# A change to a kernel

A Trainium2 kernel in raw Bass. Each change is traced through the code before it is run; then its result is given, and at the end why.

## The inputs

From the reference program:

~~~python
D_MODEL = 1024
BATCH = 1
SEQ = 256
DEPTH = 2
DEC_BATCH = 1
DEC_SEQ = 64
PAST_LEN = 512
CHUNK = 64
N_MLSTM_LAYERS = (DEPTH + 1) // 2
N_POOL_LAYERS = DEPTH // 2
MLSTM_HEADS = 4
MLSTM_HEAD_DIM = D_MODEL // MLSTM_HEADS
POOL_WINDOWS = (2, 4, 8, 16)
POOL_GROUP = D_MODEL // len(POOL_WINDOWS)
POOL_STATE = max(POOL_WINDOWS) - 1
N_MEM = 256
XATTN_HEADS = 4
XATTN_HEAD_DIM = D_MODEL // XATTN_HEADS
PEER_HEADS = 8
PEER_N_KEYS = 128
PEER_EXPERTS = PEER_N_KEYS * PEER_N_KEYS
PEER_QUERY_DIM = 256
PEER_HALF = PEER_QUERY_DIM // 2
PEER_TOPK = 16
PEER_BLOCK = 256
EPS = 1e-6
kernel_name = "streaming_mlstm_pool_peer_step"
F32 = jnp.float32
_drawn_inputs = setup_inputs
def setup_inputs(seed: int = 0) -> dict:
    key = jax.random.key(seed)
    ks = iter(jax.random.split(key, 40))
    D, H, dh = D_MODEL, MLSTM_HEADS, MLSTM_HEAD_DIM
    def nrm(shape, scale=1.0):
        return jax.random.normal(next(ks), shape, F32) * scale
    def gain(shape):
        return 1.0 + 0.02 * jax.random.normal(next(ks), shape, F32)
    return {
        "x_prompt": nrm((BATCH, SEQ, D)),
        "x_sample": nrm((DEC_BATCH, DEC_SEQ, D)),
        "state_mlstm_C": nrm((N_MLSTM_LAYERS, DEC_BATCH, H, dh, dh), 0.1),
        "state_mlstm_n": nrm((N_MLSTM_LAYERS, DEC_BATCH, H, dh), 0.1),
        "state_mlstm_m": nrm((N_MLSTM_LAYERS, DEC_BATCH, H)),
        "state_pool": nrm((N_POOL_LAYERS, DEC_BATCH, POOL_STATE, D)),
        "cache_mem_k": nrm((DEPTH, DEC_BATCH, N_MEM, XATTN_HEADS, XATTN_HEAD_DIM)),
        "cache_mem_v": nrm((DEPTH, DEC_BATCH, N_MEM, XATTN_HEADS, XATTN_HEAD_DIM)),
        "mem_prompt": nrm((BATCH, N_MEM, D)),
        "g_mix": gain((DEPTH, D)),
        "w_mlstm_in": nrm((N_MLSTM_LAYERS, D, 4 * D + 2 * H), D ** -0.5),
        "b_mlstm_i": nrm((N_MLSTM_LAYERS, H), 0.1),
        "b_mlstm_f": jnp.linspace(3.0, 6.0, H, dtype=F32)[None, :] + nrm((N_MLSTM_LAYERS, H), 0.1),
        "g_mlstm_head": gain((N_MLSTM_LAYERS, D)),
        "w_mlstm_out": nrm((N_MLSTM_LAYERS, D, D), D ** -0.5),
        "w_pool": nrm((N_POOL_LAYERS, len(POOL_WINDOWS), POOL_GROUP, POOL_GROUP), POOL_GROUP ** -0.5),
        "s_pool": gain((N_POOL_LAYERS, D)),
        "g_xattn": gain((DEPTH, D)),
        "g_mem": gain((DEPTH, D)),
        "w_xq": nrm((DEPTH, D, D), D ** -0.5),
        "w_xk": nrm((DEPTH, D, D), D ** -0.5),
        "w_xv": nrm((DEPTH, D, D), D ** -0.5),
        "w_xo": nrm((DEPTH, D, D), D ** -0.5),
        "g_ffn": gain((DEPTH, D)),
        "w_peer_q": nrm((DEPTH, D, PEER_HEADS * PEER_QUERY_DIM), D ** -0.5),
        "peer_keys": nrm((DEPTH, PEER_HEADS, 2, PEER_N_KEYS, PEER_HALF), PEER_HALF ** -0.5),
        "peer_u": nrm((DEPTH, PEER_EXPERTS, D), D ** -0.5),
        "peer_v": nrm((DEPTH, PEER_EXPERTS, D), PEER_HEADS ** -0.5),
        "g_final": gain((D,)),
    }
def setup_inputs(seed=0):
    import zlib
    import numpy as np
    out = dict(_drawn_inputs(seed))
    spreads = {}
    factors = {'s_pool': 2.821, 'g_xattn': 3.929, 'g_mem': 2.836, 'g_final': 2.733}
    for name, (base, spread) in spreads.items():
        noise = np.random.default_rng([zlib.crc32(name.encode()), seed]).standard_normal(out[name].shape)
        drawn = base * np.exp(spread * noise) if base else spread * noise
        out[name] = __import__('jax').numpy.asarray(drawn.astype(out[name].dtype))
    for name, factor in factors.items():
        out[name] = (out[name] * factor).astype(out[name].dtype)
    return out
~~~

## The kernel

This version passes the check below. Parts that the changes do not touch are left out, as marked.

~~~python
from contextlib import ExitStack
import numpy as np
import concourse.bass as bass
import concourse.mybir as mybir
F32, F32R, BF16, F16, U32 = mybir.dt.float32, mybir.dt.float32r, mybir.dt.bfloat16, mybir.dt.float16, mybir.dt.uint32
ALU, ACT, AX = mybir.AluOpType, mybir.ActivationFunctionType, mybir.AxisListType
P = 128
D = 1024
KD = D // P
TOK = 320
TILES = ((0, 128), (128, 128), (256, 64))
NP_ = 256
NS = 64
H = 4
DH = D // H
# ... lines 16 to 19 left out
NK = 128
TOPK = 16
NB = NK
AHEAD = 40
TURN_AT = 31
EXP_AT = 28
GB = 16
EARLY = AHEAD + GB
LATE = NB - EARLY
ROUNDS = LATE // 8
CATCH = EARLY // 8
# ... lines 31 to 34 left out
SLOTS = 8
SLOT_USES = [len(range(s, PICKS, SLOTS)) for s in range(SLOTS)]
STAGE_USES = [len(range(s, NGC, 3)) for s in range(3)]
GATE_UP = 32768.0
EPS = 1e-6
# ... lines 40 to 45 stand in the diff
    ("states", 8, 0), ("out", 6, 0),
    ("memT0", 4, 0), ("memk0", 4, 0), ("memv0", 4, 0), ("memkT0", 4, 0),
# ... lines 48 to 54 stand in the diff
    ("fold1", 2, 0),
]
DJ, AJ = {}, {}
_d = _a = 0
for _n, _dj, _aj in STAGES:
    DJ[_n], AJ[_n] = _d, _a
# ... lines 61 to 69 left out
FIRST_STEP, LAST_STEP = 12, 116
def steps_at(b):
    at = [min(PICKS, max(0, -(-PICKS * (n - FIRST_STEP) // (LAST_STEP - FIRST_STEP)))) for n in range(b, b + 2)]
    return range(*at)
GB_UBANKS = (2, 3)
DBANKS = (2, 3, 4, 5)
# ... lines 76 to 97 left out
    before = flat[flat.index((name, local)) - 1][0]
# ... lines 99 to 130 left out
def bands():
# ... lines 132 to 145 left out
        self.eng, self.sem, self.n, self.i, self.per, self.base = eng, sem, 0, None, 0, 0
# ... lines 147 to 170 left out
def build(nc, t_in, t_out):
    with ExitStack() as ctx:
        def sb(name, cols, dt=F32):
            return ctx.enter_context(nc.sbuf_tensor(name, [P, cols], dt))
        def sem(name):
            return ctx.enter_context(nc.semaphore(name))
# ... lines 177 to 188 left out
        small = sb("small", 64)
        arena = sb("arena", 23552)
        psum = ctx.enter_context(nc.psum_tensor("psum", [P, 8, 512], F32))
        def view(t, off, *dims):
            n = int(np.prod(dims))
            a = t[:, off:off + n]
            if len(dims) == 2:
                return a.rearrange("p (a b) -> p a b", b=dims[1])
            if len(dims) == 3:
                return a.rearrange("p (a b c) -> p a b c", b=dims[1], c=dims[2])
            if len(dims) == 4:
                return a.rearrange("p (a b c d) -> p a b c d", b=dims[1], c=dims[2], d=dims[3])
            return a
# ... lines 202 to 209 left out
        gain = view(gains, 0, 2, D)
# ... lines 211 to 216 left out
        eps_c, one_c = small[:, 15:16], small[:, 16:17]
# ... lines 218 to 241 left out
        R4 = view(arena, 13968, 6, TOK)
        wg = view(arena, 19112, KD, 2 * H)
# ... lines 244 to 253 left out
        mkT, mv_ = view(arena, 2560, KD, MEM), view(arena, 4608, 2, D)
        mk = view(arena, 6656, 2, D)
        skT, sv_ = view(arena, 8704, KD, MEM), view(arena, 10752, 2, D)
        probs = view(arena, 12800, H * 3, MEM)
        probsT = view(arena, 15872, 2, 2, TOK)
        memxs = [view(arena, at, 2, D) for at in (2560, 17152)]
# ... lines 260 to 266 stand in the diff
        cur, cur_s = view(arena, top0, 2, 2, NK), view(arena, top0 + 512, 2, NK)
        spare = view(arena, top0 + 768, 5, 2 * NK)
        v16, i16 = view(arena, top0 + 2048, 10, TOPK), view(arena, top0 + 2208, 10, TOPK).bitcast(U32)
        eq = arena[:, top0:top0 + 1024].bitcast(BF16).rearrange("p (q h k c) -> p q h k c", q=2, k=TOPK, c=TOPK)
        cand = view(arena, top0 + 2368, 5, TOPK * TOPK)
# ... lines 272 to 283 left out
        halves = arena[:, EARLY * NP_:EARLY * NP_ + 3 * 2 * 8 * P // 2].bitcast(F16).rearrange("p (b a t n) -> p b a t n", b=2, a=3, t=8)
# ... lines 285 to 296 left out
        x_loaded = [sem(f"x_loaded{t}") for t in range(3)]
        ident_loaded, tables_loaded, mix_loaded = sem("ident_loaded"), sem("tables_loaded"), sem("mix_loaded")
        w_loaded = [sem(f"w_loaded{s}") for s in range(2)]
        first_gain_loaded = sem("first_gain_loaded")
        gain_loaded = [sem(f"gain_loaded{s}") for s in range(2)]
        mem_loaded, cache_loaded, pool_loaded, prefix_loaded, keys_loaded = (
            sem(n) for n in ("mem_loaded", "cache_loaded", "pool_loaded", "prefix_loaded", "keys_loaded"))
        v_loaded = [sem(f"v_loaded{s}") for s in range(4)]
        g_loaded = [sem(f"g_loaded{s}") for s in range(3)]
        p_loaded = [sem(f"p_loaded{s}") for s in range(2)]
        g_stored = [sem(f"g_stored{s}") for s in range(3)]
        state_stored, mem_stored, pool_stored, y_stored = (
            sem(n) for n in ("state_stored", "mem_stored", "pool_stored", "y_stored"))
        d_filled, d_emptied, a_filled, a_emptied = (sem(n) for n in ("d_filled", "d_emptied", "a_filled", "a_emptied"))
        dve_step, dve_row_step, act_step = sem("dve_step"), sem("dve_row_step"), sem("act_step")
        init_done, std_ready, u_ready, mstd_ready, mu_ready = (
            sem(n) for n in ("init_done", "std_ready", "u_ready", "mstd_ready", "mu_ready"))
        gate_abs, gate_ln, gate_rows, m_ready, w_ready, mexp_ready = (
            sem(n) for n in ("gate_abs", "gate_ln", "gate_rows", "m_ready", "w_ready", "mexp_ready"))
        ws_arg, ws_ready, var_ready, sdev_ready, y_ready = (
            sem(n) for n in ("ws_arg", "ws_ready", "var_ready", "sdev_ready", "y_ready"))
        mx_ready, p_ready, pooled = (sem(n) for n in ("mx_ready", "p_ready", "pooled"))
        top_ready, exp_ready, picked_ready, oh_ready = (
            sem(n) for n in ("top_ready", "exp_ready", "picked_ready", "oh_ready"))
        w_hi_ready, w_lo_ready, quarter_used = (sem(n) for n in ("w_hi_ready", "w_lo_ready", "quarter_used"))
        vhi_ready, v_split, p_split, v_summed, acc_emptied, acc_copied = (
            sem(n) for n in ("vhi_ready", "v_split", "p_split", "v_summed", "acc_emptied", "acc_copied"))
        late_made, early_made, p_hi_ready, weighed_stored = (
            sem(n) for n in ("late_made", "early_made", "p_hi_ready", "weighed_stored"))
        acts_stored, idx_ready, rows_used = (sem(n) for n in ("acts_stored", "idx_ready", "rows_used"))
        acts_gathered = [sem(f"acts_gathered{g}") for g in range(4)]
        rows_gathered = [sem(f"rows_gathered{s}") for s in range(SLOTS)]
        turned_hi = sem("turned_hi")
        half_summed = sem("half_summed")
# ... lines 331 to 336 stand in the diff
        filled_sem = {"d": d_filled, "a": a_filled}
        def split_row(q, part):
            return w_pair[:, q // 2, part, (q % 2) * 2 * P:(q % 2 + 1) * 2 * P]
        def split_pair(q, part):
# ... lines 341 to 346 left out
        def p_block(b):
            return p_early[:, b, :] if b < EARLY else p_late[:, (b - EARLY) // 8 % 2, b % 8, :]
        def turned(stage, tiles):
            for k, (off, rows, q) in enumerate((off, rows, q) for off, rows in tiles for q in range(2)):
                n = DJ[stage] + k
                bank = psum[:, DBANKS[n % 4], :].rearrange("p (b c) -> p b c", c=P)[:, :, 0:rows]
# ... lines 353 to 356 left out
        def lower_group(eng, name, local, i):
            for q in range(4):
                raw, dst = chunk_quarter(name, local, i, q, 1)
                eng.wait_ge(w_hi_ready, i * 4 + (SPLIT[name, local][0] + q + 1))
                eng.tensor_tensor(dst, raw, chunk_quarter(name, local, i, q, 0)[1].bitcast(F32), ALU.subtract
                                  ).then_inc(w_lo_ready, 1)
        def quarter(block, m, q):
            return block[:, 2 * q:2 * q + 2, m * P:(m + 1) * P] if block.shape[-1] == 512 else block[:, m, 2 * q:2 * q + 2, :]
        def x_ready(norm, t):
# ... lines 366 to 372 stand in the diff
            return (acc_emptied, 4 * l + 2 * t + 2) if t < 2 else (d_emptied, DJ[f"fold{l}"] + 2)
        @block.sync
        def _(sp):
            for k, (off, rows) in enumerate(TILES):
                src = t_in["x_prompt"][0, off:off + rows] if k < 2 else t_in["x_sample"][0]
                sp.dma_start(x[0:rows, k, :], src).then_inc(x_loaded[k], 16)
                if k == 0:
                    sp.dma_start(gain[:, 0], t_in["gains"][0].partition_broadcast(P)).then_inc(first_gain_loaded, 16)
            flat = [(n, k) for n, cnt in WEIGHTS for k in range(cnt)]
            def chunk(stage, local, src):
                c = WC[stage] + local
                if c >= 2:
                    name, k = flat[c - 2]
                    sp.wait_ge(w_lo_ready, SPLIT[name, 0][0] + (16 * (k + 1) if name[0] != "U" else 8 * (k + 1)))
                    if name[0] == "U":
                        sp.wait_ge(v_split, NB * (int(name[1]) + 1))
                        sp.wait_ge(rows_used, PICKS * (int(name[1]) + 1))
                if c == 1:
                    sp.wait_ge(w_loaded[0], 16)
                sp.dma_start(W[c % 2], src).then_inc(w_loaded[c % 2], 16)
            def stage(name, src):
                for k in range(src.shape[0]):
                    chunk(name, k, src[k])
            stage("qk", t_in["w_qk"])
            stage("vo", t_in["w_vo"])
            stage("out", t_in["w_out"])
# ... lines 399 to 411 stand in the diff
                sp.dma_start(skT, t_in["cache_kT"][l].rearrange("(b p) m -> p b m", p=P)).then_inc(cache_loaded, 16)
                sp.dma_start(sv_, t_in["cache_v"][l].rearrange("(b p) d -> p b d", p=P)).then_inc(cache_loaded, 16)
                chunk(f"memk{l}", 1, t_in["w_xk"][l][1])
                stage(f"memv{l}", t_in["w_xv"][l])
                stage(f"xq{l}", t_in["w_xq"][l])
                stage(f"xo{l}", t_in["w_xo"][l])
                stage(f"pq{l}", t_in["w_pq"][l])
                U, V = t_in["peer_u"][l], t_in["peer_v"][l]
                for k in range(2):
                    sp.wait_ge(w_lo_ready, split_base(l, 4 * (3 + k)))
                    sp.dma_start(Ublk[k], U[k]).then_inc(w_loaded[k], 16)
                ubase = split_base(l, HP)
                with sp.Fori(0, (EARLY - 4) // 4) as i:
                    for s in range(2):
                        sp.wait_ge(w_lo_ready, i * 16 + (ubase + 8 * (s + 1)))
                        sp.dma_start(Ublk[s], U[i * 2 + (2 + s)]).then_inc(w_loaded[s], 16)
                def u_load(c):
                    sp.wait_ge(w_lo_ready, ubase + 8 * (c - 1))
                    sp.dma_start(Ublk[c % 2], U[c]).then_inc(w_loaded[c % 2], 16)
                def g_load(buffer, g):
                    sp.dma_start(g_ring[buffer], g_dram[l][:, :, g].rearrange("c j x -> j c x")).then_inc(g_loaded[buffer], 16)
# ... lines 433 to 439 left out
                for b in range(3):
                    sp.wait_ge(g_stored[b], 16 * STAGE_USES[b] * (l + 1))
                def v_load(b):
                    if b >= 4:
                        sp.wait_ge(v_split, NB * l + b - 3)
                    sp.dma_start(v_raw[b % 4], V[b // 2][:, b % 2]).then_inc(v_loaded[b % 4], 16)
# ... lines 446 to 454 left out
                for j in range(ROUNDS):
                    for q in range(4):
                        c = first + 2 + 4 * j + q
                        if first + 4 <= c < NB // 2:
                            u_load(c)
                        if q == 0 and 1 <= j < ROUNDS - 1:
                            sp.wait_ge(late_made, LATE * l + 8 * j)
                            g_load((j + 1) % 2, CATCH + j + 1)
                        if q == 2 and j + 1 < CATCH:
                            sp.wait_ge(early_made, EARLY * l + 8 * (j + 1))
# ... lines 465 to 470 stand in the diff
                            sp.wait_ge(late_made, LATE * (l + 1))
                            sp.wait_ge(weighed_stored, 16 * (LATE // 4) * (l + 1))
                        p_load((b - EARLY + 24) // 10)
                    if b >= EARLY + 12 and (b - EARLY) % 8 == 4 and k < ROUNDS:
                        sp.wait_ge(p_split, NB * l + EARLY + 8 * (k - 1))
                        p_load(k)
        @block.gpsimd
        def _(pool):
            pool.dma_start(ident, t_in["constants"][:, 0:P]).then_inc(ident_loaded, 16)
# ... lines 480 to 486 stand in the diff
            def lower_chunk(name, local, first=0):
                with pool.Fori(first, 4) as i:
                    lower_group(pool, name, local, i)
            lower_chunk("qk", 0)
            pool.dma_start(wg, t_in["w_gates"]).then_inc(mix_loaded, 16)
            pool.dma_start(b4[0:4, :], t_in["b_gates"]).then_inc(mix_loaded, 16)
            pool.wait_ge(init_done, 1)
            pool.dma_start(cst[:, P:], t_in["constants"][:, P:]).then_inc(tables_loaded, 16)
            pool.dma_start(m0c[:, 2, :], t_in["state_m"].partition_broadcast(P)).then_inc(mix_loaded, 16)
            lower_chunk("qk", 1)
            pool.dma_start(C_aug, t_in["state_Cn"].rearrange("(b p) e -> p b e", p=P)).then_inc(mix_loaded, 16)
# ... lines 498 to 510 left out
            for l in range(2):
                if l == 0:
                    gain_load(4)
                else:
                    pool.wait_ge(u_ready, 12)
                    pool.dma_start(t_out["pool_p"], u[P - POOLST:P, 1, :]).then_inc(pool_stored, 16)
                    pool.dma_start(t_out["pool_s"], u[NS - POOLST:NS, 2, :]).then_inc(pool_stored, 16)
# ... lines 518 to 527 left out
                pool.wait_ge(d_filled, DJ[f"sc{l}"] + 12)
                pool.dma_start(keysT, t_in["peer_keys"][l]).then_inc(keys_loaded, 16)
# ... lines 530 to 587 left out
            for place, t in enumerate(ORDER["final"]):
                off, rows = TILES[t]
                pool.wait_ge(u_ready, 18 + place + 1)
                dst = t_out["y_p"][off:off + rows] if t < 2 else t_out["y_s"]
# ... lines 592 to 597 left out
        def _(pe):
            def d_bank(n, i=None, per=0):
                if i is None:
                    if n >= 4:
                        pe.wait_ge(d_emptied, n - 3)
                else:
                    assert per % 4 == 0 and n >= 4
                    pe.wait_ge(d_emptied, i * per + (n - 3))
                return psum[:, DBANKS[n % 4], :]
# ... lines 607 to 626 left out
            def split_block(i, per, base, bank, filled=a_filled, quarters=range(4)):
                for q in quarters:
                    pe.wait_ge(w_lo_ready, at(i, 4 * per, base + q + 1))
                    for kk in range(2):
                        k = 2 * q + kk
                        hi, lo = split_pair(q, 0)[:, kk, :], split_pair(q, 1)[:, kk, :]
# ... lines 633 to 636 left out
            def feature_major(name, n_chunks):
                def pair(i):
# ... lines 639 to 645 left out
            def token_major(stage, name, local, tiles, bank_of=d_bank, filled=d_filled, jobs=DJ, base=0, folded=True):
                banks = [None] * len(tiles)
                for k in range(KD):
# ... lines 649 to 661 left out
                    for t, (off, rows) in enumerate(tiles):
                        hi = s_both[:, k, 0:NS] if rows == NS and folded else uT_hi[:, k, off:off + rows]
                        last = pe.matmul(banks[t][0:rows, :], hi, w_lo, start=False, stop=k == KD - 1,
                                         skip_group_check=True)
# ... lines 666 to 771 left out
            def memory(l):
# ... lines 773 to 780 left out
                for j in range(4):
# ... lines 782 to 786 left out
                    last.then_inc(d_filled, 1)
            def attend(l, norm):
# ... lines 789 to 792 left out
                for h in range(H):
                    pe.wait_ge(d_emptied, DJ[f"xq{l}"] + 2 * h + 2)
                    for t, (off, rows) in enumerate(TILES):
# ... lines 796 to 800 left out
                        last.then_inc(d_filled, 1)
                for n, h, k in av_order(l):
                    bank = d_bank(n)
                    if k < 2:
                        pe.wait_ge(p_ready, 12 * l + 3 * h + 3)
                        for t, (off, rows) in enumerate(TILES):
                            last = pe.transpose(bank[:, off:off + rows], probs[0:rows, 3 * h + t, k * P:(k + 1) * P],
                                                ident[0:rows, 0:rows])
                    else:
                        pe.wait_ge(d_emptied, av_pt_done(l, h))
                        c0 = (2 * h + k - 2) * P
                        for vv, a, z in ((mv_, 0, NP_), (sv_, NP_, TOK)):
                            for m in range(2):
                                last = pe.matmul(bank[:, a:z], vv[:, m, c0:c0 + P], probsT[:, h % 2, m, a:z],
                                                 start=m == 0, stop=m == 1)
                    last.then_inc(d_filled, 1)
# ... lines 817 to 822 stand in the diff
                ph, vh = phl[r % 3], vhl[r % 3]
                for t in range(2):
                    hi, lo = ph[:, t * P:(t + 1) * P], ph[:, NP_ + t * P:NP_ + (t + 1) * P]
                    for lhs, part in ((hi, 0), (hi, 1), (lo, 0)):
                        for n in range(2):
                            last = pe.matmul(psum[:, 2 + 2 * t + n, :], lhs, vh[:, part, n * 512:(n + 1) * 512],
# ... lines 829 to 834 stand in the diff
                pe.wait_ge(d_emptied, DJ[f"fn{l}"] + 6)
                pe.wait_ge(keys_loaded, 16 * (l + 1))
                for i in range(2):
                    for kind, m in PQ_ORDER:
                        if kind == "q":
                            split_block(i, 8, split_base(l, m), a_bank(AJ[f"pq{l}"] + m, i, 8))
                        else:
                            pe.wait_ge(a_emptied, i * 8 + (AJ[f"pq{l}"] + m + 1))
                            bank = d_bank(DJ[f"pq{l}"] + m, i, 8)
                            for t, (off, rows) in enumerate(TILES):
# ... lines 845 to 847 left out
                            last.then_inc(d_filled, 1)
# ... lines 849 to 854 left out
                for t, (off, rows) in enumerate(TILES[:2]):
# ... lines 856 to 859 left out
                    last.then_inc(d_filled, 1)
# ... lines 861 to 881 left out
                for n in range(4):
                    last = pe.matmul(psum[:, 2 + n, :], phl[0][:, 0:P], vhl[0][:, 0, 0:512], start=True, stop=False,
                                     skip_group_check=True)
                last.then_inc(v_summed, 2)
                with pe.Fori(0, LATE // 4) as i:
                    for r in range(4):
                        split_block(i, 4, split_base(l, HP + EARLY + r), a_bank(AJ[f"ur{l}"] + r, i, 4))
# ... lines 889 to 892 left out
                for n in range(2):
                    pe.wait_ge(acc_copied, 2 * l + n + 1)
                    pe.matmul(psum[0:NS, n, :], fold, acc_tmp[:, n, :], start=True, stop=True).then_inc(d_filled, 1)
                for b in range(120, NB):
                    v_block(l, b // 6, b % 6, b == NB - 1)
# ... lines 898 to 920 stand in the diff
        @block.scalar
        def _(act):
            step = Chain(act, act_step)
            def row_stats(norm, t):
                rows = TILES[t][1]
                sm, v = x_ready(norm, t)
                act.wait_ge(sm, v)
                step(act.activation(u[0:rows, t, :], x[0:rows, t, :], ACT.Square, accum_out=ss[0:rows, t:t + 1]))
                act.activation(std[0:rows, t:t + 1], ss[0:rows, t:t + 1], ACT.Sqrt, bias=eps_c[0:rows, :], scale=1.0 / D
                               ).then_inc(std_ready, 1)
            def norm_stats(norm):
                act.activation(small[:, 54:55], one_c, ACT.Sqrt)
                for t in ORDER[norm]:
                    row_stats(norm, t)
            def copy_transposes(stage, tiles):
                for n, before, bank, hi, lo in turned(stage, tiles):
                    act.wait_ge(d_filled, n + 1)
                    act.activation(hi, bank, ACT.Copy).then_inc(turned_hi, 1)
            def mem_stats(l):
# ... lines 940 to 949 stand in the diff
            def upper_chunk(name, local, part, behind=None):
                base, used, prev = SPLIT[name, local]
                after_rows = prev is not None and follows_rows(name, local)
                def group(i):
                    for q in range(4):
# ... lines 955 to 967 left out
                        raw, dst = chunk_quarter(name, local, i, q, 0)
                        act.activation(dst, raw, ACT.Copy).then_inc(w_hi_ready, 1)
# ... lines 970 to 1067 left out
            def peer(l):
# ... lines 1069 to 1156 left out
                def p_high(b):
                    if b < EARLY:
                        act.wait_ge(early_made, EARLY * l + b + 1)
# ... lines 1160 to 1162 left out
                    act.wait_ge(v_summed, (NB + 2) * l + max(b, 2))
                    act.activation(phl[b % 3][:, 0:NP_], p_block(b), ACT.Copy).then_inc(p_hi_ready, 1)
                def vhi(b):
                    act.wait_ge(v_loaded[b % 4], 16 * (NB // 4 * l + b // 4 + 1))
                    act.wait_ge(v_summed, (NB + 2) * l + max(b, 2))
                    act.activation(vhl[b % 3][:, 0, :], v_raw[b % 4], ACT.Copy).then_inc(vhi_ready, 1)
                def late_round(i, last=False):
                    for r in range(8):
# ... lines 1171 to 1179 left out
                        if r % 4 == 0:
                            act.wait_ge(acts_stored, i * 32 + 16 * (first_group + EARLY // 4 + group - 1))
                            if not (isinstance(i, int) and i == 0):
                                act.wait_ge(weighed_stored, i * 32 + 16 * (LATE // 4 * l + group - 1))
                        act.activation(s_act[:, buffer, r % 4, :], psum[:, ABANKS[n % 4], 0:TOK], ACT.Gelu).then_inc(a_emptied, 1)
                        if isinstance(i, int) and i == 0 and r == 0:
                            store_samples(EARLY // 4 - 1, 1, AJ[f"gb{l}"] + 5 * (GB - 1) + U_JOB + 1)
# ... lines 1187 to 1193 left out
                for b in range(1, NB):
                    p_high(b)
                    if b + 1 < NB:
                        vhi(b + 1)
            mem_stats(0)
            upper_chunk("out", 0, 1)
# ... lines 1200 to 1206 stand in the diff
                norm_stats(f"fn{l}")
                peer(l)
            norm_stats("final")
        @block.vector
        def _(dve):
            step = Chain(dve, dve_step)
            row_step = Chain(dve, dve_row_step)
            def full(n, i=None, per=0):
                dve.wait_ge(d_filled, n + 1 if i is None else i * per + (n + 1))
                return psum[:, DBANKS[n % 4], :]
            def scale_rows(norm, index, gidx, places=(0, 1, 2)):
                if gidx == 0:
                    dve.wait_ge(first_gain_loaded, 16)
                else:
                    dve.wait_ge(gain_loaded[gidx % 2], 16 * ((gidx + 1) // 2))
                for place in places:
                    t = ORDER[norm][place]
# ... lines 1224 to 1226 left out
                    dve.scalar_tensor_tensor(out=u[0:rows, t, :], in0=x[0:rows, t, :], scalar=rstd[0:rows, t:t + 1],
                                             in1=gain[0:rows, gidx % 2, :], op0=ALU.mult, op1=ALU.mult).then_inc(u_ready, 1)
            def empty_transposes(stage, tiles):
                for n, before, bank, hi, lo in turned(stage, tiles):
                    dve.wait_ge(turned_hi, before + 1)
                    dve.tensor_tensor(lo, bank, hi.bitcast(F32), ALU.subtract).then_inc(d_emptied, 1)
            def add_to_x(stage, halves=(0, 1)):
                for c in halves:
                    for t, (off, rows) in enumerate(TILES):
                        dst = x[0:rows, t, c * 512:(c + 1) * 512]
                        bank = full(DJ[stage] + 3 * c + t)
                        ins = dve.tensor_tensor(dst, bank[0:rows, :], dst, ALU.add)
                        if t == 2:
                            step(ins)
                            ins = dve.tensor_tensor(dst, bank[NS:2 * NS, :], dst, ALU.add)
                        ins.then_inc(d_emptied, 1)
# ... lines 1243 to 1274 left out
            for c in range(2):
                for t, (off, rows) in enumerate(TILES):
                    bank = full(DJ["v"] + 3 * c + t)
                    dst = v_aug[0:rows, t, 2 * c:2 * c + 2, 0:DH]
                    ins = dve.tensor_copy(dst, bank[0:rows, :].rearrange("p (h e) -> p h e", e=DH))
                    if t == 2:
                        step(ins)
                        ins = dve.tensor_tensor(dst, bank[NS:2 * NS, :].rearrange("p (h e) -> p h e", e=DH), dst, ALU.add)
# ... lines 1283 to 1297 left out
            for h in range(H):
                for t, (off, rows) in enumerate(TILES):
                    a, z = ((0, 128), (128, 384), (384, 448))[t]
                    ins = dve.tensor_reduce(rmax[0:rows, t, h:h + 1], wts[0:rows, h, a:z], AX.X, ALU.max)
# ... lines 1302 to 1308 left out
            def gate_gain(c, t):
                rows = TILES[t][1]
                dst = u[0:rows, t, c * 512:(c + 1) * 512]
# ... lines 1312 to 1332 left out
            for t, (off, rows) in enumerate(TILES):
                for q in range(2):
                    bank = full(n)
                    for hh in range(2):
                        h = 2 * q + hh
                        ins = dve.tensor_scalar(kw[0:rows, t, h * DH:(h + 1) * DH], bank[0:rows, hh * DH:(hh + 1) * DH],
# ... lines 1339 to 1346 left out
            for hh in range(H + 1):
# ... lines 1348 to 1352 left out
                if hh >= 1:
                    h = hh - 1
                    for t in range(2):
                        dve.tensor_copy(hn[:, t, h, :], full(n)[:, 0:VA]).then_inc(d_emptied, 1)
# ... lines 1357 to 1361 left out
                    dve.tensor_tensor(hn[0:NS, 2, h, :], full(n)[0:NS, 0:VA], qc_tmp[0:NS, h % 2, :], ALU.add).then_inc(d_emptied, 1)
# ... lines 1363 to 1371 left out
            step(dve.scalar_tensor_tensor(out=rinv, in0=hn[:, :, :, DH], scalar=-1.0, in1=hn[:, :, :, DH], op0=ALU.mult, op1=ALU.max))
            step(dve.tensor_tensor(rinv, rinv, emneg, ALU.max))
            step(dve.reciprocal(rinv, rinv))
            for t, (off, rows) in enumerate(TILES):
                for h in range(H):
                    ins = dve.bn_aggr(mv[0:rows, t, h, :], bnst[0:rows, 4 * t + h, :])
            step(ins)
            step(dve.tensor_tensor(sdev, mv[:, :, :, 1], rinv, ALU.mult))
            dve.tensor_tensor(sdev, sdev, rinv, ALU.mult).then_inc(var_ready, 1)
            dve.wait_ge(sdev_ready, 1)
            step(dve.reciprocal(srec, sdev))
            step(dve.tensor_tensor(srec, srec, rinv, ALU.mult))
            dve.scalar_tensor_tensor(out=nmean, in0=mv[:, :, :, 0], scalar=-1.0, in1=srec, op0=ALU.mult, op1=ALU.mult
                                     ).then_inc(norm_ready, 1)
            for t, (off, rows) in enumerate(TILES):
                for h in range(H):
                    y = hn[0:rows, t, h, 0:DH]
# ... lines 1389 to 1397 stand in the diff
                                             op0=ALU.mult, op1=ALU.mult).then_inc(mu_ready, 1)
            empty_transposes("yT", TILES)
            for b in range(KD):
                dve.scalar_tensor_tensor(out=C_aug[:, b, :], in0=C_aug[:, b, :], scalar=gstate[:, b // 2:b // 2 + 1],
                                         in1=full(DJ["states"] + b)[:, 0:VA], op0=ALU.mult, op1=ALU.add
                                         ).then_inc(d_emptied, 1)
            memory_rows(0)
            add_to_x("out")
            def memory(l):
# ... lines 1407 to 1409 left out
                for k, (name, c, dst) in enumerate(order):
                    if k < 3:
# ... lines 1412 to 1414 left out
                        for t in range(2):
                            dve.tensor_copy(dst[:, t, c * 512:(c + 1) * 512], full(DJ[name] + 2 * c + t)).then_inc(d_emptied, 1)
# ... lines 1417 to 1424 left out
            def attend(l, norm):
                empty_transposes(f"xn{l}", TILES)
                for m in range(8):
                    dve.tensor_copy(qT[:, m, :], full(DJ[f"xq{l}"] + m)[:, 0:TOK]).then_inc(d_emptied, 1)
# ... lines 1429 to 1434 left out
                for j in range(3 * H):
# ... lines 1436 to 1438 left out
                    dve.tensor_scalar(nmx[0:rows, j:j + 1], nmx[0:rows, j:j + 1], -DH ** -0.5, None, ALU.mult).then_inc(mx_ready, 1)
# ... lines 1440 to 1472 left out
            def choose(l):
# ... lines 1474 to 1518 left out
                for t in range(2):
                    dve.tensor_scalar(bits[:, t, 0].rearrange("p (h k) -> p h k", k=TOPK), pos_by_head[:, :, t, :], 4, None,
                                      ALU.logical_shift_right)
                    ins = dve.tensor_scalar(bits[:, t, 1].rearrange("p (h k) -> p h k", k=TOPK), pos_by_head[:, :, t, :], 15, None,
# ... lines 1523 to 1565 left out
            def peer(l, norm):
# ... lines 1567 to 1601 left out
                with dve.Fori(0, GB // 4) as i:
                    step.loop(i, 16)
                    for c in range(8):
# ... lines 1605 to 1614 left out
                        dve.tensor_tensor(spread(oh[:, half, 1]), spread(oh[:, half, 1]),
                                          gate_pairs[:, 1, tok, :].unsqueeze(2).to_broadcast(every), ALU.mult).then_inc(oh_ready, 1)
# ... lines 1617 to 1622 left out
                def p_low(b):
                    ph = phl[b % 3]
                    dve.wait_ge(p_hi_ready, NB * l + b + 1)
                    dve.tensor_tensor(ph[:, NP_:2 * NP_], p_block(b), ph[:, 0:NP_].bitcast(F32), ALU.subtract).then_inc(p_split, 1)
                def v_low(b):
                    dve.wait_ge(vhi_ready, NB * l + b + 1)
# ... lines 1629 to 1645 left out
                for b in range(1, NB):
                    p_low(b)
                    if b + 1 < NB:
                        v_low(b + 1)
                    for k in steps_at(b):
                        gather_step(l, k)
                    if b == LAST_STEP:
# ... lines 1653 to 1665 stand in the diff
                        dve.wait_ge(half_summed, l + 1)
                    else:
                        dve.wait_ge(v_summed, (NB + 2) * (l + 1))
                    for n in range(2):
                        dst = x[:, t, n * 512:(n + 1) * 512]
                        dve.scalar_tensor_tensor(out=dst, in0=psum[:, 2 + 2 * t + n, :], scalar=1.0 / GATE_UP, in1=dst,
                                                 op0=ALU.mult, op1=ALU.add).then_inc(acc_emptied, 1)
            memory(0)
# ... lines 1674 to 1694 stand in the diff
            scale_rows("final", 6, 10, (1, 2))
def av_order(l):
    n = DJ[f"av{l}"]
    for h in range(H + 1):
        for k in ((0, 1) if h < H else ()):
# ... lines 1700 to 1707 left out
OUTPUTS = {"y_p": (NP_, D), "y_s": (NS, D), "Cn_p": (D, VA), "m_p": (1, H), "pool_p": (POOLST, D),
           "mem_k": (2, MEM, D), "mem_v": (2, MEM, D), "Cn_s": (D, VA), "m_s": (1, H), "pool_s": (POOLST, D)}
def chunks(w):
    return np.ascontiguousarray(w.reshape(KD, P, -1, 512).transpose(2, 1, 0, 3))
# ... lines 1712 to 1742 left out
def kernel(**inputs):
# ... lines 1744 to 1747 left out
    t_in = {k: nc.dram_tensor(k, v.shape, F32, kind="ExternalInput").ap() for k, v in arrays.items()}
    t_out = {k: nc.dram_tensor(k, shape, F32, kind="ExternalOutput").ap() for k, shape in OUTPUTS.items()}
# ... lines 1750 to 1752 left out
~~~

## The check

Each version is built for the chip and then run in the instruction-level simulator with its race detector on. The run must end, and the outputs must be finite and agree with the reference within bounds. A version can fail by a data race, a semaphore race, a deadlock, NaN or inf, wrong values, a read of memory that it has not written, or a refusal by the build. The simulator fills memory that was never written with NaN and refuses most reads of bytes that still belong to an earlier tile.

## Change 1, to the kernel above

~~~diff
--- before.py
+++ after.py
@@ -40,6 +40,7 @@
 NEG = -1e30
 POOLW = (2, 4, 8, 16)
 POOLST = 15
+REACH = 16
 STAGES = [
     ("mixn0", 6, 0), ("qk", 16, 0), ("gates", 2, 0), ("v", 6, 0), ("cols", 1, 0), ("rb", 4, 0),
     ("o", 0, 6), ("sel", 1, 0), ("qkt", 12, 0), ("ktok", 6, 0), ("mix", 20, 0), ("statep", 8, 0), ("yT", 6, 0),
@@ -48,7 +49,7 @@
     ("xn0", 6, 0), ("xq0", 8, 0), ("sc0", 12, 0), ("av0", 16, 0), ("xo0", 6, 0),
     ("fn0", 6, 0), ("pq0", HP, HP), ("up0", 0, AHEAD), ("slot0", 2, 0), ("gb0", 0, 5 * GB), ("ur0", 0, LATE),
     ("fold0", 2, 0),
-    ("pool", 20, 0),
+    ("pool", 8, 0),
     ("memT1", 4, 0), ("memk1", 4, 0), ("memv1", 4, 0), ("memkT1", 4, 0),
     ("xn1", 6, 0), ("xq1", 8, 0), ("sc1", 12, 0), ("av1", 16, 0), ("xo1", 6, 0),
     ("fn1", 6, 0), ("pq1", HP, HP), ("up1", 0, AHEAD), ("slot1", 2, 0), ("gb1", 0, 5 * GB), ("ur1", 0, LATE),
@@ -260,7 +261,7 @@
         wpool = view(arena, 0, 4, 2, DH)
         bandp, bands_ = view(arena, 2048, 4, 2, NP_), view(arena, 4096, 4, NS)
         plT = view(arena, 4352, KD, TOK)
-        pool_tmp = view(arena, 8192, 2, DH)
+        pool_tmp = view(arena, 6912, 2, 512)
         pqT = view(arena, 0, KD, TOK)
         keysT = view(arena, 2560, HP, NK)
         top0 = AHEAD * NP_
@@ -331,6 +332,8 @@
         samples_paired = sem("samples_paired")
         norm_ready, z_ready = sem("norm_ready"), sem("z_ready")
         prefix_clear, zero_ready, u32_ready = sem("prefix_clear"), sem("zero_ready"), sem("u32_ready")
+        sample_band_filled, sample_band_copied, sample_pool_filled = (
+            sem(n) for n in ("sample_band_filled", "sample_band_copied", "sample_pool_filled"))
         block = ctx.enter_context(nc.Block())
         def at(i, per, n):
             return n if i is None else i * per + n
@@ -366,7 +369,7 @@
             if norm == "mix0":
                 return x_loaded[t], 16
             if norm in ("xn0", "xn1"):
-                return (d_emptied, DJ["out"] + 4 + t) if norm == "xn0" else (pooled, 9 + t + 1)
+                return (d_emptied, DJ["out"] + 4 + t) if norm == "xn0" else (pooled, (4, 6, 2)[t])
             if norm in ("fn0", "fn1"):
                 return d_emptied, DJ["xo" + norm[2]] + 4 + t
             l = 0 if norm == "mix1" else 1
@@ -399,13 +402,7 @@
             for l in range(2):
                 if l == 0:
                     sp.wait_ge(d_emptied, DJ["mix"] + 20)
-                else:
-                    sp.wait_ge(p_split, NB)
-                    sp.dma_start(wpool, t_in["w_pool"]).then_inc(pool_loaded, 16)
-                    sp.dma_start(arena[:, 2048:4352], t_in["bands"]).then_inc(pool_loaded, 16)
-                    sp.wait_ge(prefix_clear, 1)
-                    sp.dma_start(u[NS:NS + POOLST, 2, :], t_in["state_pool"]).then_inc(prefix_loaded, 16)
-                sp.dma_start(memxs[l], t_in["mem_prompt"].rearrange("(b p) d -> p b d", p=P)).then_inc(mem_loaded, 16)
+                    sp.dma_start(memxs[0], t_in["mem_prompt"].rearrange("(b p) d -> p b d", p=P)).then_inc(mem_loaded, 16)
                 chunk(f"memk{l}", 0, t_in["w_xk"][l][0])
                 if l == 0:
                     sp.wait_ge(state_stored, 64)
@@ -465,6 +462,17 @@
                             g_load(2, j + 1)
                 for b in range(4, NB):
                     v_load(b)
+                    if l == 0 and b == 116:
+                        sp.wait_ge(p_split, 17)
+                        sp.dma_start(arena[:, 2048:4352], t_in["bands"]).then_inc(pool_loaded, 16)
+                    if l == 0 and b == 118:
+                        sp.dma_start(wpool, t_in["w_pool"]).then_inc(pool_loaded, 16)
+                    if l == 0 and b == 122:
+                        sp.wait_ge(prefix_clear, 1)
+                        sp.dma_start(u[NS:NS + POOLST, 2, :], t_in["state_pool"]).then_inc(prefix_loaded, 16)
+                    if l == 0 and b == 124:
+                        sp.wait_ge(p_split, EARLY + 64)
+                        sp.dma_start(memxs[1], t_in["mem_prompt"].rearrange("(b p) d -> p b d", p=P)).then_inc(mem_loaded, 16)
                     k = (b - EARLY - 4) // 8 + 1
                     if b in (EARLY - 24, EARLY - 14):
                         if b == EARLY - 24:
@@ -480,7 +488,7 @@
             def gain_load(k):
                 if k >= 2:
                     sm, v = {"mix0": (u_ready, 3), "head": (y_ready, 12), "mem0": (mu_ready, 2), "xn0": (u_ready, 6),
-                             "fn0": (u_ready, 9), "mix1": (u_ready, 12), "spool": (pooled, 12),
+                             "fn0": (u_ready, 9), "mix1": (u_ready, 12), "spool": (pooled, 6),
                              "mem1": (mu_ready, 4), "xn1": (u_ready, 15)}[GAINS[k - 2]]
                     pool.wait_ge(sm, v)
                 pool.dma_start(gain[:, k % 2], t_in["gains"][k].partition_broadcast(P)).then_inc(gain_loaded[k % 2], 16)
@@ -817,6 +825,15 @@
                 pe.wait_ge(d_emptied, DJ[f"av{l}"] + 16)
                 for c in range(2):
                     token_major(f"xo{l}", f"xo{l}", c, TILES, base=3 * c)
+            def sample_bands():
+                pe.wait_ge(pool_loaded, 32)
+                pe.wait_ge(prefix_loaded, 16)
+                pe.wait_ge(u_ready, 10)
+                pe.wait_ge(acc_copied, 2)
+                for b in range(KD):
+                    last = pe.matmul(psum[:, 6, b * NS:(b + 1) * NS], u[:, 2, b * P:(b + 1) * P], bands_[:, b // 2, :],
+                                     start=True, stop=True)
+                last.then_inc(sample_band_filled, 1)
             def v_block(l, i, r, last_block=False):
                 pe.wait_ge(p_split, i * 6 + (NB * l + r + 1))
                 pe.wait_ge(v_split, i * 6 + (NB * l + r + 1))
@@ -829,6 +846,8 @@
                                              start=False, stop=False, skip_group_check=True)
                     if last_block and t == 0:
                         last.then_inc(half_summed, 1)
+                        if l == 0:
+                            sample_bands()
                 last.then_inc(v_summed, 1)
             def peer(l, norm):
                 u_transposes(f"fn{l}", norm)
@@ -898,23 +917,34 @@
             memory(0)
             attend(0, 1)
             peer(0, 2)
-            pe.wait_ge(pool_loaded, 32)
-            pe.wait_ge(prefix_loaded, 16)
-            pe.wait_ge(u_ready, 12)
-            for b in range(KD):
-                bank = d_bank(DJ["pool"] + b)
-                for s in range(2):
-                    pe.matmul(bank[:, 0:NP_], u[:, s, b * P:(b + 1) * P], bandp[:, b // 2, s, :], start=s == 0, stop=s == 1)
-                pe.matmul(bank[:, NP_:TOK], u[:, 2, b * P:(b + 1) * P], bands_[:, b // 2, :], start=True, stop=True
-                          ).then_inc(d_filled, 1)
-            for g in range(4):
-                pe.wait_ge(d_emptied, DJ["pool"] + 2 * g + 2)
-                for t, (off, rows) in enumerate(TILES):
-                    bank = d_bank(DJ["pool"] + KD + 3 * g + t)
+            def pool_groups(bank, t, pair):
+                off, rows = TILES[t]
+                for g in (2 * pair, 2 * pair + 1):
                     for c in range(2):
-                        last = pe.matmul(bank[0:rows, 0:DH], plT[:, 2 * g + c, off:off + rows], wpool[:, g, c, :],
-                                         start=c == 0, stop=c == 1)
+                        last = pe.matmul(bank[0:rows, g % 2 * DH:(g % 2 + 1) * DH], plT[:, 2 * g + c, off:off + rows],
+                                         wpool[:, g, c, :], start=c == 0, stop=c == 1)
+                return last
+            pe.wait_ge(sample_band_copied, 1)
+            pe.wait_ge(d_emptied, DJ["fold0"] + 2)
+            for pair in range(2):
+                pool_groups(psum[:, pair, :], 2, pair).then_inc(sample_pool_filled, 1)
+            pe.wait_ge(acc_emptied, 4)
+            for t in range(2):
+                pe.wait_ge(u_ready, 11 + t)
+                for q in range(2):
+                    bank = d_bank(DJ["pool"] + 2 * t + q)
+                    for b in range(4 * q, 4 * q + 4):
+                        lo = b % 4 * P
+                        last = pe.matmul(bank[:, lo:lo + P], u[:, t, b * P:(b + 1) * P], bandp[:, b // 2, t, t * P:(t + 1) * P],
+                                         start=True, stop=t == 0, skip_group_check=True)
+                        if t == 1:
+                            last = pe.matmul(bank[:, lo:lo + REACH], u[:, 0, b * P:(b + 1) * P], bandp[:, b // 2, 0, P:P + REACH],
+                                             start=False, stop=True, skip_group_check=True)
                     last.then_inc(d_filled, 1)
+            for t in range(2):
+                pe.wait_ge(d_emptied, DJ["pool"] + 2 * t + 2)
+                for pair in range(2):
+                    pool_groups(d_bank(DJ["pool"] + 4 + 2 * t + pair), t, pair).then_inc(d_filled, 1)
             memory(1)
             attend(1, 4)
             peer(1, 5)
@@ -940,10 +970,11 @@
                 if l == 0:
                     act.wait_ge(y_ready, 12)
                 else:
-                    act.wait_ge(d_filled, DJ["pool"] + 8)
-                    act.wait_ge(pool_stored, 32)
+                    act.wait_ge(d_filled, DJ["pool"] + 4)
                 act.wait_ge(mem_loaded, 16 * (l + 1))
                 for t in range(2):
+                    if l and t:
+                        act.wait_ge(pool_stored, 32)
                     step(act.activation(u[:, t, :], memxs[l][:, t, :], ACT.Square, accum_out=mss[:, t:t + 1]))
                     act.activation(mstd[:, t:t + 1], mss[:, t:t + 1], ACT.Sqrt, bias=eps_c, scale=1.0 / D
                                    ).then_inc(mstd_ready, 1)
@@ -1200,7 +1231,18 @@
             upper("out", 1)
             for l in range(2):
                 if l:
-                    norm_stats("mix1")
+                    act.activation(small[:, 54:55], one_c, ACT.Sqrt)
+                    row_stats("mix1", 2)
+                    act.wait_ge(sample_band_filled, 1)
+                    act.activation(plT[:, :, NP_:TOK], psum[:, 6, :].rearrange("p (b c) -> p b c", c=NS), ACT.Copy
+                                   ).then_inc(sample_band_copied, 1)
+                    row_stats("mix1", 0)
+                    row_stats("mix1", 1)
+                    for k in range(4):
+                        n, t, q = DJ["pool"] + k, k // 2, k % 2
+                        act.wait_ge(d_filled, n + 1)
+                        act.activation(plT[:, 4 * q:4 * q + 4, t * P:(t + 1) * P],
+                                       psum[:, DBANKS[n % 4], :].rearrange("p (b c) -> p b c", c=P), ACT.Copy).then_inc(d_emptied, 1)
                     mem_stats(1)
                 memory(l)
                 attend(l)
@@ -1389,9 +1431,11 @@
                     dve.wait_ge(z_ready, 4 * t + h + 1)
                     dve.tensor_tensor(y, y, u[0:rows, t, h * DH:(h + 1) * DH], ALU.mult).then_inc(y_ready, 1)
             def memory_rows(l):
-                gidx = 2 if l == 0 else 7
-                dve.wait_ge(gain_loaded[gidx % 2], 16 * ((gidx + 1) // 2))
                 for t in range(2):
+                    memory_row(l, t)
+            def memory_row(l, t):
+                    gidx = 2 if l == 0 else 7
+                    dve.wait_ge(gain_loaded[gidx % 2], 16 * ((gidx + 1) // 2))
                     dve.wait_ge(mstd_ready, 2 * l + t + 1)
                     step(dve.reciprocal(mrstd[:, t:t + 1], mstd[:, t:t + 1]))
                     dve.scalar_tensor_tensor(out=u[:, t, :], in0=memxs[l][:, t, :], scalar=mrstd[:, t:t + 1], in1=gain[:, gidx % 2, :],
@@ -1653,13 +1697,13 @@
                         dve.wait_ge(rows_used, PICKS * (l + 1))
                         for n in range(2):
                             dve.tensor_copy(acc_tmp[:, n, :], psum[:, 6 + n, :]).then_inc(acc_copied, 1)
+                    if l == 0 and b == LAST_STEP + 2:
+                        dve.memset(u[NS:P, 2, :], 0.0).then_inc(prefix_clear, 1)
                     if b == 125:
                         for n in range(2):
                             dst = x[0:NS, 2, n * 512:(n + 1) * 512]
                             full(DJ[f"fold{l}"] + n)
                             dve.tensor_tensor(dst, psum[0:NS, n, :], dst, ALU.add).then_inc(d_emptied, 1)
-                if l == 0:
-                    dve.memset(u[NS:P, 2, :], 0.0).then_inc(prefix_clear, 1)
                 scale_rows(*(("mix1", 3, 5) if l == 0 else ("final", 6, 10)), (0,))
                 for t in range(2):
                     if t == 0:
@@ -1674,21 +1718,33 @@
             attend(0, 1)
             peer(0, 2)
             scale_rows("mix1", 3, 5, (1, 2))
-            for b in range(KD):
-                dve.tensor_copy(plT[:, b, :], full(DJ["pool"] + b)[:, 0:TOK]).then_inc(d_emptied, 1)
+            def add_pooled(k, t, pair):
+                rows = TILES[t][1]
+                if t == 2:
+                    dve.wait_ge(sample_pool_filled, pair + 1)
+                    bank = psum[:, pair, :]
+                else:
+                    n = DJ["pool"] + 4 + 2 * t + pair
+                    bank = full(n)
+                if k >= 2:
+                    dve.wait_ge(pooled, k - 1)
+                tmp, dst = pool_tmp[0:rows, k % 2, :], x[0:rows, t, pair * 512:(pair + 1) * 512]
+                ins = dve.tensor_tensor(tmp, bank[0:rows, :], gain[0:rows, 0, pair * 512:(pair + 1) * 512], ALU.mult)
+                if t == 2:
+                    step(ins)
+                else:
+                    ins.then_inc(d_emptied, 1)
+                    dve.wait_ge(d_emptied, n + 1)
+                dve.tensor_tensor(dst, dst, tmp, ALU.add).then_inc(pooled, 1)
             dve.wait_ge(gain_loaded[0], 16 * 3)
-            for g in range(4):
-                if g == 3:
-                    memory_rows(1)
-                for t, (off, rows) in enumerate(TILES):
-                    n = DJ["pool"] + KD + 3 * g + t
-                    if 3 * g + t >= 2:
-                        dve.wait_ge(pooled, 3 * g + t - 1)
-                    tmp, dst = pool_tmp[0:rows, (3 * g + t) % 2, :], x[0:rows, t, g * DH:(g + 1) * DH]
-                    dve.tensor_tensor(tmp, full(n)[0:rows, 0:DH], gain[0:rows, 0, g * DH:(g + 1) * DH], ALU.mult
-                                      ).then_inc(d_emptied, 1)
-                    dve.wait_ge(d_emptied, n + 1)
-                    dve.tensor_tensor(dst, dst, tmp, ALU.add).then_inc(pooled, 1)
+            add_pooled(0, 2, 0)
+            add_pooled(1, 2, 1)
+            add_pooled(2, 0, 0)
+            memory_row(1, 0)
+            add_pooled(3, 0, 1)
+            memory_row(1, 1)
+            add_pooled(4, 1, 0)
+            add_pooled(5, 1, 1)
             memory(1)
             attend(1, 4)
             peer(1, 5)
~~~

### Trace

1. Hunks in order.
   - `REACH = 16` is added, and the `pool` stage shrinks from 20 to 8 D jobs.
   - `pool_tmp` moves to arena 6912, shape 2x512.
   - Three semaphores are added: `sample_band_filled`, `sample_band_copied`, `sample_pool_filled`.
   - `x_ready` for xn1 becomes `pooled` (4, 6, 2).
   - On sync, the l=1 loads of bands, wpool, prefix and memxs[1] move into the v_load loop at b = 116, 118, 122, 124.
   - The gain wait for `spool` becomes `pooled` 6.
   - PE gains `sample_bands` (bank 6) inside the last v_block, `pool_groups` (banks 0, 1 and D banks), and bands split by t.
   - ACT `mem_stats(1)` gets new waits. ACT also copies the sample bands and the four band banks into `plT`, incrementing `d_emptied` for the four band banks.
   - DVE gets `memory_row`, a memset at b = 118, and `add_pooled`.

2. Job numbering. Removing 12 jobs keeps every later `DJ` unchanged mod 4, so `DBANKS[n % 4]` and the asserts hold. The new jobs are 4 bands plus 4 groups = 8. `d_filled` gets one increment for each, and `d_emptied` gets 4 from ACT and 4 from DVE.

3. Arena. Bands cover 2048..4352, which is p_early blocks 8..16; `sp.wait_ge(p_split, 17)` covers blocks 0..16, and wpool (blocks 0..7) comes later on the same queue. `plT` is 4352..6912 and `pool_tmp` 6912..7936, with no overlap. ACT writes `plT` after `sample_band_filled`, which follows PE's wait for all 128 `p_split`. skT and sv_ at 8704..12800 were behind `p_split, NB`; those are blocks 34..49, done by the remaining wait for 120. The placement of `p_late` is left out, but 120 retires blocks up to 119, so only its half 0 (120..127) may still be live when memxs[1] lands. Whether half 0 reaches 17152 cannot be seen.

4. Could sync hang at b = 122 on `prefix_clear`? DVE reaches its memset at b = 118 after `v_low(119)`. V blocks up to 122 are already issued, and the p_load for blocks 120..127 goes out at b = 116. The ACT `p_high(118)` wait is `v_summed` 118, met by blocks up to 115. No cycle there.

5. Could `sample_bands` hang? It needs `u_ready` 10 from DVE's place 0 after its loop. That needs std of tile 2 from `row_stats("mix1", 2)`, which waits only on fold0's two `d_emptied`, given at b = 125. ACT leaves its loop on `v_summed` 127, reached after block 124. Then `acc_copied` 2 comes from b = 116. It proceeds, and bank 6 is free because DVE has copied it.

6. u rows. The memset writes partitions 64..127 of tile 2, the prefix DMA writes 64..78 after `prefix_clear`, and ACT/DVE write 0..63: disjoint. Any gather use of u is left out, though `rows_used` full at b = 116 precedes the memset. `mem_stats(1)` overwrites u[:,0] after `d_filled` pool+4, when both band reads are over, and u[:,1] after `pool_stored, 32`.

7. Band values. Tile 0 uses only its own band; tile 1 uses its own plus tile 0 for columns 128..143. The largest window, 16, reaches 15 rows back, so REACH 16 suffices. In a bank, each `start=True` clears bits, but the previous 128-column block has already received its short add. The Trainium skill's PSUM page says bits, not data, are cleared, so the values stand.

8. Banks 0 and 1 for the sample groups: PE waits `d_emptied` fold0+2, DVE's last read of them. `acc_emptied, 4` covers banks 2..5 before the bands.

9. DVE `add_pooled`: k = 0, 1 are the sample halves, 2, 3 tile 0, 4, 5 tile 1. `pooled` therefore reaches 2, 4, 6, matching (4, 6, 2). The tmp slot is reused behind `pooled, k - 1`.

10. `d_emptied` across engines. Write B for `DJ["pool"]`. ACT empties jobs B..B+3 with increments on `d_emptied`; DVE empties B+4..B+7 on the same semaphore. PE order: fill B..B+3, wait B+2, fill B+4 (`d_bank` wait B+1) and B+5 (wait B+2). The first two increments can only be ACT's, since DVE waits on `full(B+4)`. That wait is sound.

11. Next, PE at t = 1 waits `d_emptied >= B+4`. Which increments can meet it? ACT 0, 1, 2, 3 is intended. But DVE's multiply for job B+4 needs only `d_filled` B+5, which PE gives after ACT's first two copies. `ins.then_inc(d_emptied, 1)` can therefore land before ACT copies job B+3, and ACT 0, 1, 2 plus DVE's job 4 also totals B+4.

12. Does anything close this? `dve.wait_ge(d_emptied, n + 1)` = B+5 needs all four ACT copies, but it stands after DVE's own increment, so it protects only the jobs after B+4. `memory_row(1, 0)` waits on ACT's `mstd_ready`, but comes after `add_pooled(2, 0, 0)`. `mem_stats` is behind the copies on ACT but gates nothing before job 4. The gain wait is on a DMA. No line orders ACT's copy of B+3 before DVE's increment for B+4.

13. Consequence: after the early pass, PE's `d_bank(B+7)` wait is again B+4, so it may write the bank of job B+3 while ACT still reads it. `pool_groups(..., 1, 1)` also reads `plT` blocks 4..7, columns 128..255, which are that copy's output. In likely timing ACT's copy of 512 columns ends before PE's four matmuls plus DVE's multiply, so values would come out right. The ordering rests on timing alone.

14. Ranking: hangs, values, legality and space look sound in the printed lines. The one fault is the shared counter. Two engines raise `d_emptied` unordered, and PE's wait for B+4 can be met by different increments. The forecast is a semaphore race report, with the unseen `p_late` placement as the lesser doubt.

Verdict before the run: it fails with a semaphore race (chance of passing: 24 in 100).

### Result

The version failed with a semaphore race.

~~~text
SemaphoreRace: DVE (I-19353) increments semaphore 133:d_emptied from 196 to 197 and is not ordered after PE (I-7716)'s wait for it >= 196, which can be met by Activation (I-13770) (incremented it to 195), Activation (I-13772) (incremented it to 196) and also by Activation (I-13770) (incremented it to 195) and this update: on hardware the wait may pass after either.
~~~

## Trying a fix

Step 11 found it: `DJ["pool"]` is 192, so PE's wait for 196 is the B+4 wait; Activation's 195 and 196 are jobs B+2 and B+3, and DVE's update empties B+4. DVE must wait for all four copies before its first increment there.

~~~diff
--- before.py
+++ after.py
@@ -1740,4 +1740,5 @@
             add_pooled(0, 2, 0)
             add_pooled(1, 2, 1)
+            dve.wait_ge(d_emptied, DJ["pool"] + 4)
             add_pooled(2, 0, 0)
             memory_row(1, 0)
~~~

Only ACT's four copies can now raise `d_emptied` from 192 to 196, and every later DVE increment follows them, so PE's waits up to 196 have one meaning. No cycle arises: PE fills all four band banks without anything from `add_pooled(2, 0, 0)`, and the second and third `u_ready` increments precede it on DVE. The counts stay the same. What remains is a fault hidden behind this one, most likely the arena placement of `memxs[1]` beside the unseen `p_late`. Chance of passing: 80 in 100.

The patched version passed the check.

The pass confirms that the one added wait orders DVE's first pool increment behind ACT's four copies; the patched version was not run on a chip. The patch cures the fault. It gives up one overlap: the multiply for job 196 can no longer run beside ACT's last two copies, though only its increment had to wait. The line that sets `HP` is left out; that it is 16, on which 192 rests, is inferred from the counts in the message. The printed lines show no second place to mend.

## Why change 1 failed

For a wait for at least a count, an increment that the wait did not count is safe when it is ordered after the wait or after the increments that the wait counted. DVE's for job B+4 was ordered after neither. In the kernel before the change DVE alone emptied the pool jobs, so its queue ordered the counts.

The result on a chip could be wrong (not run). PE could read `plT` blocks 4..7, columns 128..255, before ACT writes them. It could also fill job 199's bank while ACT reads job 195's data in that same bank, which the Trainium skill's PSUM page calls a `PSUM_COLLISION`.

The trace in hindsight. The forecast was right, by the real cause. Step 11 decided it, and step 12 correctly found that the wait for B+5 comes after DVE's own increment. Step 10 also holds: the first two increments can only be ACT's.

The patched version's pass settles, for the simulator only, step 3's open doubt about `memxs[1]` against `p_late`, which rested on left-out lines. Step 5's claim that place 0 of mix1 is tile 2 rested on the unprinted `ORDER`, though ACT's `row_stats("mix1", 2)` coming first supports it.

To carry over. When a change moves some of the emptying copies to another engine but keeps one shared counter, check for each wait whether an increment of one engine can stand in for one of the other's that the wait is meant to count. It cannot if it is ordered after the wait or after the increments that the wait counts. A wait placed after that increment does not protect it.
